# A change to a kernel

A Trainium2 kernel in raw Bass. Each change is traced through the code before it is run; then its result is given, and at the end why.

## The inputs

From the reference program:

~~~python
D_MODEL = 1024
BATCH = 1
SEQ = 1024
DEPTH = 1
CHUNK = 64
Q_BLOCK = 128
PLE_DIM = 256
D_FF = 4 * D_MODEL
EPS = 1e-6
GLA_HEADS = 4
GLA_DK = D_MODEL // 16
GLA_DV = D_MODEL // 8
GLA_GATE_RANK = 16
GLA_TAU = 16.0
GLA_WIDTH = GLA_HEADS * GLA_DV
MLA_HEADS = 8
MLA_NOPE = 64
MLA_ROPE = 32
MLA_V = 64
MLA_QK = MLA_NOPE + MLA_ROPE
MLA_Q_RANK = 256
MLA_KV_RANK = 128
MLA_WIDTH = MLA_HEADS * MLA_V
ROPE_THETA = 10000.0
D_MIX = GLA_WIDTH + MLA_WIDTH
IN_SPLITS = (GLA_HEADS * GLA_DK, GLA_HEADS * GLA_DK, GLA_WIDTH, GLA_GATE_RANK,
             GLA_WIDTH, MLA_Q_RANK, MLA_KV_RANK, MLA_ROPE)
D_IN = (GLA_HEADS * GLA_DK * 2 + GLA_WIDTH * 2 + GLA_GATE_RANK
        + MLA_Q_RANK + MLA_KV_RANK + MLA_ROPE)
CTX_LEN = 256
GRID_W = 64
N_MIXERS = 3
N_ATTN = (DEPTH + 2) // N_MIXERS
N_FNET = (DEPTH + 1) // N_MIXERS
N_RWKV = DEPTH // N_MIXERS
NORM_EPS = 1e-6
DA_HEADS = 8
DA_HEAD_DIM = D_MODEL // DA_HEADS // 2
ROPE_BASE = 10000.0
SUBLN_EPS = 1e-5
FN_GROUPS = 8
def setup_inputs(seed=0):
    out = dict(first_inputs(seed))
    for name, value in second_inputs(seed + 1).items():
        if name != "x":
            out[name + "_2"] = value
    return out
def setup_inputs(seed=0):
    import zlib
    import numpy as np
    out = dict(_drawn_inputs(seed))
    spreads = {}
    factors = {'gla_gate_b': 3.049,
     'mla_q_norm': 7.237,
     'mla_kv_norm': 3.843,
     'qk_norm_q': 6.832,
     'qk_norm_k': 6.745,
     'ple_norm': 4.795,
     'b_ple_gate': 4.874,
     'ctx_2': 8.0,
     'c_ctx_2': 7.507,
     'norm_gain_2': 8.0,
     'ada_b_2': 8.0,
     'final_gain_2': 7.722,
     'da_lam_q_2': 8.0,
     'da_lam_k_2': 8.0,
     'da_subln_gain_2': 22.15}
    for name, (base, spread) in spreads.items():
        noise = np.random.default_rng([zlib.crc32(name.encode()), seed]).standard_normal(out[name].shape)
        drawn = base * np.exp(spread * noise) if base else spread * noise
        out[name] = jnp.asarray(drawn.astype(out[name].dtype))
    for name, factor in factors.items():
        out[name] = (out[name] * factor).astype(out[name].dtype)
    return out
~~~

## The kernel

This version passes the check below. Parts that the changes do not touch are left out, as marked.

~~~python
from contextlib import ExitStack
import concourse.bass as bass
from concourse import mybir
F32 = mybir.dt.float32
F32R = mybir.dt.float32r
I32 = mybir.dt.int32
ALU = mybir.AluOpType
ACT = mybir.ActivationFunctionType
AX = mybir.AxisListType
P = 128
S = 1024
D = 1024
TT = S // P
KT = D // P
NCOL = 512
HALVES = S // NCOL
# ... lines 17 to 25 left out
SLOTS = 4
# ... lines 27 to 128 left out
class Weights:
    def __init__(self, chip, name, ctx, groups, done=None):
# ... lines 131 to 135 left out
        self.loaded = [c.sem(f"{name}_w_loaded{i}", ctx) for i in range(SLOTS)]
# ... lines 137 to 141 left out
        self.first = [sum(len(x) for x in groups[:g]) for g in range(len(groups) + 1)]
# ... lines 143 to 145 left out
    def load_chunk(self, sp, n):
# ... lines 147 to 150 left out
        for piece in (ap if isinstance(ap, list) else [ap]):
            w = piece.shape[1]
            sp.dma_start(self.stage[:, n % SLOTS, at:at + w], piece).then_inc(self.loaded[n % SLOTS], 16)
# ... lines 154 to 160 left out
    def split_hi(self, act, n):
        g, k, _ = self.chunks[n]
        act.wait_ge(self.loaded[n % SLOTS], 16 * self._loads(n))
# ... lines 164 to 193 left out
class GlaFirst:
# ... lines 195 to 198 left out
    def __init__(self, chip, ctx):
        c = chip
        self.c, self.nc = c, c.nc
        sb = lambda n, s, dt=F32: c.sb("gf_" + n, s, dt, ctx=ctx, side="right")
        sem = lambda n: c.sem("gf_" + n, ctx)
        UT, NQ = self.UT, self.NQ
        self.qk = sb("qk", [P, 2, 2, UT])
        self.diff = sb("diff", [P, 2, UT])
        self.glowT = sb("glowT", [GR, S])
        self.w2, self.gb = sb("w2", [GR, 2 * P]), sb("gb", [P, 2])
        self.reset, self.low, self.mag, self.b, self.expn = (sb(x, [P, UT]) for x in ("reset", "low", "mag", "b", "expn"))
        self.dec = sb("dec", [P, 2, 4])
        self.cond_in, self.cond = sb("cond_in", [P, KT, 2]), sb("cond", [P, KT, 32])
        with ExitStack() as up:
            up_sb = lambda n, s: c.sb("pp_" + n, s, F32R, ctx=up, side="right")
            self.cT = up_sb("cT_hi", [P, 2, 3, P]), up_sb("cT_lo", [P, 2, 3, P])
            self.wq = up_sb("wq_hi", [P, 2, 768]), up_sb("wq_lo", [P, 2, 768])
            self.wk = up_sb("wk_hi", [P, 1024]), up_sb("wk_lo", [P, 1024])
        self.qs, self.ks = sb("qs", [P, NQ + 1, UT]), sb("ks", [P, NQ + 1, UT])
        self.expo = sb("expo", [P, 2, UT])
        sb("expo_rest", [P, UT])
        self.q, self.k = self.qk[:, 0], self.qk[:, 1]
        (self.loaded, self.qk_loaded, self.reset_ready, self.gl_turned, self.gl_ready, self.pre_ready, self.mag_ready,
         self.low_ready, self.ln_ready, self.b_ready, self.diff_ready, self.exp_ready, self.q_used, self.k_used,
         self.act_done, self.dve_done, self.cond_loaded, self.cond_zero, self.cond_ready) = (
            sem(x) for x in ("loaded", "qk_loaded", "reset_ready", "gl_turned", "gl_ready", "pre_ready", "mag_ready",
                             "low_ready", "ln_ready", "b_ready", "diff_ready", "exp_ready", "q_used", "k_used",
                             "act_done", "dve_done", "cond_loaded", "cond_zero", "cond_ready"))
    def difference(self, slot, block_len, ref, sign=1):
        bb = self.b[:].rearrange("p (n t) -> p n t", t=block_len)
        rr = bb[:, :, ref:ref + 1].to_broadcast([P, self.UT // block_len, block_len])
        o = self.diff[:, slot].rearrange("p (n t) -> p n t", t=block_len)
        return self.nc.vector.tensor_tensor(o, bb, rr, ALU.subtract) if sign > 0 else \
            self.nc.vector.tensor_tensor(o, rr, bb, ALU.subtract)
    def turn_low(self, pe, half, bank, zc, ident):
        if half:
            pe.wait_ge(self.gl_ready, half)
        for i in range(4):
            last = self.nc.tensor.transpose(bank[0:GR, i * P:(i + 1) * P], zc[:, 4 * half + i, 0:GR], ident[:])
        last.then_inc(self.gl_turned, 1)
    def gates(self, pe, bank):
        pe.wait_ge(self.gl_ready, 2)
        pe.wait_ge(self.loaded, 32)
        self.nc.tensor.matmul(bank[:], self.w2[:, 0:P], self.glowT[:, 0:self.UT], start=True, stop=True)\
            .then_inc(self.pre_ready, 1)
    def low_out(self, act, half, bank):
        act.wait_ge(self.gl_turned, half + 1)
        self.nc.scalar.activation(self.glowT[:, half * NCOL:(half + 1) * NCOL], bank[0:GR, :], ACT.Copy)\
            .then_inc(self.gl_ready, 1)
    def logarithm(self, act, bank):
        act.wait_ge(self.pre_ready, 1)
        self.nc.scalar.activation(self.mag[:], bank[:], ACT.Abs, bias=self.gb[:, 0:1]).then_inc(self.mag_ready, 1)
        act.wait_ge(self.mag_ready, 1)
        self.nc.scalar.activation(self.mag[:], self.mag[:], ACT.Exp, scale=-1.0).then_inc(self.act_done, 1)
        act.wait_ge(self.act_done, 1)
        self.nc.scalar.activation(self.mag[:], self.mag[:], ACT.Ln, bias=1.0).then_inc(self.ln_ready, 1)
    def level(self, act, i):
        act.wait_ge(self.diff_ready, i + 1)
        if i == 2:
            act.wait_ge(self.q_used, 1)
            act.wait_ge(self.k_used, 1)
        self.nc.scalar.activation(self.diff[:, i % 2], self.diff[:, i % 2], ACT.Abs).then_inc(self.act_done, 1)
        act.wait_ge(self.act_done, 2 + i)
        self.nc.scalar.activation(self.expo[:, i % 2], self.diff[:, i % 2], ACT.Exp, scale=-1.0 / self.TAU)\
            .then_inc(self.exp_ready, 1)
    def both_signs(self, act):
        act.wait_ge(self.diff_ready, 4)
        act.wait_ge(self.q_used, 2)
        act.wait_ge(self.k_used, 2)
        self.nc.scalar.activation(self.expo[:, 1], self.diff[:, 1], ACT.Exp, scale=1.0 / self.TAU)\
            .then_inc(self.exp_ready, 1)
        self.nc.scalar.activation(self.expn[:], self.diff[:, 1], ACT.Exp, scale=-1.0 / self.TAU).then_inc(self.exp_ready, 1)
    def across(self, act):
        act.wait_ge(self.q_used, 3)
        act.wait_ge(self.k_used, 3)
        self.nc.scalar.activation(self.expo[:, 0], self.b[:], ACT.Exp, scale=1.0 / self.TAU).then_inc(self.exp_ready, 1)
        act.wait_ge(self.diff_ready, 5)
        act.wait_ge(self.q_used, 4)
        self.nc.scalar.activation(self.expo[:, 1], self.diff[:, 0], ACT.Exp, scale=1.0 / self.TAU)\
            .then_inc(self.exp_ready, 1)
    def decayed_query(self, dve, i, need, src):
        dve.wait_ge(self.exp_ready, need)
        self.nc.vector.tensor_tensor(self.qs[:, i], self.q[:, 0], src, ALU.mult).then_inc(self.q_used, 1)
# ... lines 282 to 292 stand in the diff
        dve.wait_ge(self.dve_done, 1)
        dve.wait_ge(self.reset_ready, 2)
        nc.vector.tensor_tensor_scan(self.b[:], self.reset[:], self.low[:], 0.0, ALU.mult, ALU.add).then_inc(self.b_ready, 1)
        dve.wait_ge(self.b_ready, 1)
        self.difference(0, 2 * self.LEVELS[0], self.LEVELS[0] - 1).then_inc(self.diff_ready, 1)
        self.difference(1, 2 * self.LEVELS[1], self.LEVELS[1] - 1).then_inc(self.diff_ready, 1)
    def upper_levels(self, dve):
        self.decayed_query(dve, 0, 1, self.expo[:, 0])
        self.difference(0, 2 * self.LEVELS[2], self.LEVELS[2] - 1).then_inc(self.diff_ready, 1)
        self.decayed_query(dve, 1, 2, self.expo[:, 1])
        self.difference(1, 16, 7).then_inc(self.dve_done, 1)
        dve.wait_ge(self.dve_done, 2)
        self.nc.vector.tensor_scalar(self.diff[:, 1], self.diff[:, 1], 80.0 * self.TAU, -80.0 * self.TAU, ALU.min, ALU.max)\
            .then_inc(self.diff_ready, 1)
    def lower_levels(self, dve):
        self.decayed_query(dve, 2, 3, self.expo[:, 0])
        self.difference(0, P, P - 1, -1).then_inc(self.diff_ready, 1)
        self.decayed_query(dve, 3, 4, self.expo[:, 1])
    def last_level(self, dve):
        dve.wait_ge(self.exp_ready, 6)
        self.nc.vector.tensor_copy(self.dec[:, 0], self.expo[:, 0].rearrange("p (c t) -> p c t", t=P)[:, :, P - 1])\
            .then_inc(self.dve_done, 1)
        self.decayed_query(dve, 4, 6, self.expo[:, 0])
def project_and_prepare(nc, chip, a, d, first):
    c = chip
    GW = 256
    ZW = GR + MQR + MKVR + MROPE
    QW = MH * MQK // 2
    KVW = MH * (MNOPE + MV) // 2
    TWO_PI_HI, TWO_PI_MID, TWO_PI_LO = 6.28125, 0.0019350051879882812, 3.0199159819e-07
    w_in = a["w_in"][0]
    g_low = GH * GDK * 2 + GH * GDV
    g_r = g_low + GR
    c_q = g_r + GH * GDV
    first_col = [None, 0, GW, g_r, g_r + GW, NCOL, NCOL + GW]
    GATE = (3, 4)
    FEATURE = (1, 2)
    GROUPS = len(first_col)
    outs = [(g, o) for g in range(GROUPS) for o in range(4 if g in FEATURE else TT)]
    halves_of = lambda g: 2 if g == 0 or g in FEATURE else 1
    slots = [(n, part) for n, (g, o) in enumerate(outs) for part in range(halves_of(g))]
    first_out = [min(n for n, (x, _) in enumerate(outs) if x == g) for g in range(GROUPS)]
    Z = 2 * TT
    START = 5
    PERIOD = 7
# ... lines 338 to 345 stand in the diff
    with ExitStack() as ctx:
        sb = lambda n, s, dt=F32: c.sb("pp_" + n, s, dt, ctx=ctx)
        sem = lambda n: c.sem("pp_" + n, ctx)
        free = c.H[:].rearrange("p a n -> p (a n)")
        zc = free[:, 0:TT * ZW].rearrange("p (t n) -> p t n", t=TT)
        at = TT * ZW
        nrm = free[:, at:at + 4 * MH * MQK].rearrange("p (b q h n) -> p b q h n", b=2, q=2, h=MH)
        w_f = free[:, at:at + 3 * 1024].rearrange("p (m n) -> p m n", m=3)
        at += 3 * 1024
        junk = free[:, at:at + 1280]
        with ExitStack() as early:
            rows = c.sb("pp_rows", [P, 4, D], ctx=early)
            scaled = c.sb("pp_scaled", [P, 2, D], ctx=early)
        qk_hi = sb("qk_hi", [MQK, 2, MH, P], F32R)
        qk_lo = sb("qk_lo", [MQK, 2, MH, P], F32R)
        ring = sb("ring", [P, RING, NCOL])
        gain_row = first.diff[:].rearrange("p a n -> p (a n)")
        x_mean, x_rstd = sb("x_mean", [P, TT]), sb("x_rstd", [P, TT])
        (cT_hi, cT_lo), (wq_hi, wq_lo), (wk_hi, wk_lo) = first.cT, first.wq, first.wk
        zjunk = sb("zjunk", [P, MQR])
        cn = sb("cn", [P, 2, 384])
        ss = sb("ss", [P, TT, 3])
        ssm = sb("ssm", [P, TT, 2])
        rstd = sb("rstd", [P, TT, 2])
        gc = sb("gc", [P, 3])
        gq, gk = sb("gq", [P, MQK]), sb("gk", [P, MQK])
        pos_i = sb("pos_i", [P, TT], I32)
        pos = sb("pos", [P, TT])
        freq = sb("freq", [P, 16])
        with ExitStack() as early:
            ang, t1, t2 = (c.sb(f"pp_{x}", [P, TT, 16], ctx=early) for x in ("ang", "t1", "t2"))
            turn_i = c.sb("pp_turn_i", [P, TT, 16], I32, ctx=early)
        v_lo = sb("v_lo", [P, MH, MV], F32R)
        cos, sin = sb("cos", [P, TT, 16]), sb("sin", [P, TT, 16])
        rop = sb("rop", [P, 2, 4, MH, 16])
        ssh, msh, rsh = sb("ssh", [P, 2, 2, MH]), sb("msh", [P, 2, 2, MH]), sb("rsh", [P, 2, 2, MH])
        v_hi = sb("v_hi", [P, MH, MV], F32R)
        stage = first.qk[:].rearrange("p a b n -> p (a b) n")
        piece_stage = stage.rearrange("p a (b n) -> p (a b) n", b=2)
        w_hi, w_lo = sb("w_hi", [P, KT, 2 * GW], F32R), sb("w_lo", [P, KT, 2 * GW], F32R)
        up_bank = c.banks("pp_up", ctx, 4)
        c_bank, turn_bank = c.banks("pp_turn", ctx, 2)
        p_bank = c.banks("pp_ps", ctx, 2)
        x_loaded = [sem(f"x_loaded{t}") for t in range(TT)]
        gain_loaded = sem("gain_loaded")
        x_squared, x_mean_ready, x_rstd_ready, x_scaled, x_turned, x_hi_ready, x_lo_ready = (
            sem(n) for n in ("x_squared", "x_mean_ready", "x_rstd_ready", "x_scaled", "x_turned", "x_hi_ready", "x_lo_ready"))
        z_loaded = [sem(f"z_loaded{i}") for i in range(SLOTS)]
        w_loaded = [sem(f"w_loaded{i}") for i in range(2 * SLOTS)]
        w_hi_ready, w_lo_ready = sem("w_hi_ready"), sem("w_lo_ready")
        result_ready, copied = sem("result_ready"), sem("copied")
        stored = [sem(f"stored{i}") for i in range(RING)]
        loaded, norm_gains_loaded = sem("loaded"), sem("norm_gains_loaded")
        u_loaded = [sem(f"u_loaded{n}") for n in range(3)]
        u_hi_ready, u_split = sem("u_hi_ready"), sem("u_split")
        dve_step, pool_step = sem("dve_step"), sem("pool_step")
        ss_ready, rstd_ready = sem("ss_ready"), sem("rstd_ready")
        c_scaled, c_turned, c_hi, c_lo = sem("c_scaled"), sem("c_turned"), sem("c_hi"), sem("c_lo")
        table_arg, table_ready = sem("table_arg"), sem("table_ready")
        up_q_ready, up_k_ready, norm_read = sem("up_q_ready"), sem("up_k_ready"), sem("norm_read")
        squares, head_ss, mean_ready, head_rstd, v_hi_ready, v_lo_ready = (
            sem(x) for x in ("squares", "head_ss", "mean_ready", "head_rstd", "v_hi_ready", "v_lo_ready"))
        roped, turned, hi_ready, lo_ready = sem("roped"), sem("turned"), sem("hi_ready"), sem("lo_ready")
        q_out, v_out = sem("q_out"), sem("v_out")
        block = ctx.enter_context(nc.Block())
        u_rows = [a["mla_w_uq"][0, 0:P, :], a["mla_w_uq"][0, P:2 * P, :], a["mla_w_ukv"][0]]
        u_dst = [(wq_hi[:, 0], wq_lo[:, 0]), (wq_hi[:, 1], wq_lo[:, 1]), (wk_hi[:], wk_lo[:])]
        tok_of = lambda t: slice(t * P, (t + 1) * P)
        def head_bank(t, m):
            return up_bank[0] if t == TT - 1 and m % 2 else turn_bank
        def x_bank(t, b):
            return up_bank[2 * (t % 2) + b] if t < 4 else turn_bank
        def turned_at(s):
            if s < 2:
                return [(s + 1, 0), (s + 1, 1)]
            t, b = divmod(s + 4, 2)
            return [(t, b)] if t < TT else []
        def squared_at(s):
            return s + 2 if s < 2 else s // 2 + 3 if s % 2 == 0 and s < 10 else None
        def width(g):
# ... lines 426 to 432 left out
        def result(n):
            g, o = outs[n]
            bank = p_bank[n % 2]
            if g in FEATURE:
                f, h = divmod(o, HALVES)
                return bank[:], ring[:, n % RING, :], d["gqk"][2 * (g - 1) + f, :, h * NCOL:(h + 1) * NCOL]
            name = "gr" if g in GATE else "gv"
            cols = slice((g - 3) % 2 * GW, (g - 3) % 2 * GW + GW)
            return bank[:, 0:GW], ring[:, n % RING, 0:GW], d[name][o][:, cols]
# ... lines 442 to 444 left out
        def _(sp):
# ... lines 446 to 464 left out
            sp.dma_start(gc[:, 0:2], a["mla_q_norm"][0].rearrange("(k p) -> p k", p=P)).then_inc(loaded, 16)
            sp.dma_start(gc[:, 2:3], a["mla_kv_norm"][0].rearrange("(k p) -> p k", p=P)).then_inc(loaded, 16)
            sp.dma_start(gq[:], a["qk_norm_q"].to_broadcast([P, MQK])).then_inc(loaded, 16)
            sp.dma_start(gk[:], a["qk_norm_k"].to_broadcast([P, MQK])).then_inc(loaded, 16)
            sp.dma_start(pos_i[:], a["positions"][0].rearrange("(t p) -> p t", p=P)).then_inc(loaded, 16)
            sp.dma_start(freq[:], a["inv_freq"].to_broadcast([P, 16])).then_inc(loaded, 16)
# ... lines 471 to 480 left out
            sp.dma_start(first.w2[:], a["gla_gate_w2"][0]).then_inc(first.loaded, 16)
            sp.dma_start(first.gb[:], a["gla_gate_b"][0].rearrange("(k p) -> p k", p=P)).then_inc(first.loaded, 16)
# ... lines 483 to 594 left out
        def _(act):
# ... lines 596 to 608 left out
            def take(n):
# ... lines 610 to 620 left out
                bank, held, _ = result(n)
                if n - first_out[1] >= RING:
                    act.wait_ge(stored[n % RING], 16 * stores_at(n - RING))
                nc.scalar.activation(held, bank, ACT.Silu if g in GATE else ACT.Copy,
# ... lines 625 to 627 left out
            def latents_high(t):
                act.wait_ge(loaded, 16 * 6)
                act.wait_ge(c_turned, t + 1)
                for j in range(3):
                    nc.scalar.activation(cT_hi[:, t % 2, j, :], c_bank[:, j * P:(j + 1) * P], ACT.Copy,
# ... lines 633 to 680 left out
            for s in range(STEPS):
# ... lines 682 to 713 left out
                if s in LOW_TURNS:
                    first.low_out(act, LOW_TURNS.index(s), c_bank)
                if s == CONDITION:
# ... lines 717 to 719 left out
                if s == LOGARITHM:
                    act.preload_act_table_set("natural_log_exp_and_others")
                    act.wait_ge(first.loaded, 32)
                    first.logarithm(act, c_bank)
                if s == UPPER:
# ... lines 725 to 727 left out
                if s == LOWER:
                    first.level(act, 2)
                    first.both_signs(act)
                if s == ACROSS:
# ... lines 732 to 738 left out
        def _(dve):
# ... lines 740 to 752 left out
            def latents_low(t):
                dve.wait_ge(c_hi, 3 * t + 3)
                for j in range(3):
                    nc.vector.scalar_tensor_tensor(
                        out=cT_lo[:, t % 2, j, :], in0=c_bank[:, j * P:(j + 1) * P], scalar=gc[:, j:j + 1],
# ... lines 758 to 785 left out
                steps[0] += 1
                dve.wait_ge(squares, 4 * t + 4)
                step(nc.vector.tensor_reduce(out=ssh[:, b, 1], in_=junk[:, 768:1280].rearrange("p (h n) -> p h n", h=MH),
                                             op=ALU.add, axis=AX.X))
                nc.vector.tensor_scalar(ssh[:, b, 1], ssh[:, b, 1], ss[:, t, 2:3], None, ALU.add).then_inc(head_ss, 1)
            def values_low(t):
                dve.wait_ge(v_hi_ready, 2 * t + 2)
                for g in range(2):
                    last = nc.vector.tensor_tensor(
                        v_lo[:, 4 * g:4 * g + 4, :],
                        up_bank[2 + g][:].rearrange("p (h n) -> p h n", h=4)[:, :, MNOPE:],
                        v_hi[:, 4 * g:4 * g + 4, :].bitcast(F32), ALU.subtract)
                last.then_inc(v_lo_ready, 1)
            def normed(t):
                b = t % 2
                dve.wait_ge(head_rstd, t + 1)
                rs = rsh[:, b]
                for g in range(2):
                    hs = slice(4 * g, 4 * g + 4)
                    nc.vector.tensor_tensor(nrm[:, b, 0, hs], up_bank[g][:, 0:QW].rearrange("p (h n) -> p h n", h=4),
                                            rs[:, 0, hs].unsqueeze(2).to_broadcast([P, 4, MQK]), ALU.mult)\
                        .then_inc(norm_read, 1)
                    nc.vector.tensor_tensor(nrm[:, b, 1, hs, 0:MNOPE],
                                            up_bank[2 + g][:].rearrange("p (h n) -> p h n", h=4)[:, :, 0:MNOPE],
                                            rs[:, 1, hs].unsqueeze(2).to_broadcast([P, 4, MNOPE]), ALU.mult)\
                        .then_inc(norm_read, 1)
                step(nc.vector.tensor_tensor(nrm[:, b, 1, :, MNOPE:],
                                             zc[:, t, 400:432].unsqueeze(1).to_broadcast([P, MH, MROPE]),
                                             rs[:, 1].unsqueeze(2).to_broadcast([P, MH, MROPE]), ALU.mult))
            def rope(t, q):
                b = t % 2
                g = (gq, gk)[q]
                x = nrm[:, b, q]
                dve.wait_ge(norm_read, 4 * t + 4)
                step(nc.vector.tensor_tensor(x, x, g[:].unsqueeze(1).to_broadcast([P, MH, MQK]), ALU.mult))
                x1, x2 = x[:, :, 64:80], x[:, :, 80:96]
                cs = cos[:, t].unsqueeze(1).to_broadcast([P, MH, 16])
                sn = sin[:, t].unsqueeze(1).to_broadcast([P, MH, 16])
                for m, (u, v) in enumerate(((x1, cs), (x2, sn), (x2, cs), (x1, sn))):
                    nc.vector.tensor_tensor(rop[:, b, m], u, v, ALU.mult).then_inc(dve_step, 1)
                steps[0] += 4
                dve.wait_ge(dve_step, steps[0])
                nc.vector.tensor_tensor(x1, rop[:, b, 0], rop[:, b, 1], ALU.subtract).then_inc(roped, 1)
                nc.vector.tensor_tensor(x2, rop[:, b, 2], rop[:, b, 3], ALU.add).then_inc(roped, 1)
            def low(t, m):
                q, g = divmod(m, 2)
                dve.wait_ge(hi_ready, 4 * t + m + 1)
                nc.vector.tensor_tensor(qk_lo[:, q, 4 * g:4 * g + 4, :],
                                        head_bank(t, m)[0:MQK].rearrange("p (h n) -> p h n", h=4),
                                        qk_hi[:, q, 4 * g:4 * g + 4, :].bitcast(F32), ALU.subtract).then_inc(lo_ready, 1)
            def scale_x(t):
                dve.wait_ge(x_rstd_ready, t + 1)
                nc.vector.scalar_tensor_tensor(out=scaled[:, t % 2], in0=rows[:, t % 4], scalar=x_rstd[:, t:t + 1],
                                               in1=gain_row, op0=ALU.mult, op1=ALU.mult).then_inc(x_scaled, 1)
            def x_low(t, b):
                dve.wait_ge(x_hi_ready, 2 * t + b + 1)
                nc.vector.tensor_tensor(c.Xlo.halves[b][:, :, tok_of(t)],
                                        x_bank(t, b)[:].rearrange("p (j n) -> p j n", j=4),
                                        c.Xhi.halves[b][:, :, tok_of(t)].bitcast(F32), ALU.subtract).then_inc(x_lo_ready, 1)
            dve.wait_ge(gain_loaded, 16)
            for t in range(4):
                scale_x(t)
                if t:
                    for b in range(2):
                        x_low(t - 1, b)
            dve.wait_ge(loaded, 16 * 6)
            tables()
            scale_x(4)
            for b in range(2):
                x_low(3, b)
            latents_scaled(0)
            x_low(4, 0)
            latents_scaled(1)
            x_low(4, 1)
            scale_x(5)
            latents_low(0)
            x_low(5, 0)
            scale_x(6)
            x_low(5, 1)
            dve.wait_ge(table_ready, 2)
# ... lines 866 to 871 stand in the diff
                if t >= 1:
                    low(t - 1, 0)
                if t < TT:
                    values_low(t)
                if t == 0:
                    x_low(6, 1)
                if t >= 1:
                    low(t - 1, 1)
# ... lines 880 to 886 stand in the diff
                    first.upper_levels(dve)
                if t == 0:
                    x_low(7, 0)
                if t + 1 < TT:
# ... lines 891 to 906 stand in the diff
        def _(pe):
            def project(s):
                n, part = slots[s]
                g, o = outs[n]
                parts = halves_of(g)
                bank = p_bank[n % 2][:, 0:NCOL if g in FEATURE else width(g)]
                if part == 0 and n >= 2:
                    pe.wait_ge(copied, n - 1)
                if g == 0:
                    pe.wait_ge(x_lo_ready, 2 * o + part + 1)
                for k in range(part * KT // parts, (part + 1) * KT // parts):
                    if o == 0:
                        pe.wait_ge(w_lo_ready, g * KT + k + 1)
                    cols = columns(g)
                    if g in FEATURE:
                        f, h = divmod(o, HALVES)
                        ws = slice(cols.start + f * P, cols.start + (f + 1) * P)
                        ah, al = w_hi[:, k, ws], w_lo[:, k, ws]
                        bh, bl = (x[:, k, h * NCOL:(h + 1) * NCOL] for x in (c.Xhi, c.Xlo))
                    else:
                        ah, al = (x[:, k, o * P:(o + 1) * P] for x in (c.Xhi, c.Xlo))
                        bh, bl = w_hi[:, k, cols], w_lo[:, k, cols]
                    nc.tensor.matmul(bank, ah, bh, start=k == 0, stop=False, skip_group_check=True)
                    nc.tensor.matmul(bank, ah, bl, start=False, stop=False, skip_group_check=True)
                    last = nc.tensor.matmul(bank, al, bh, start=False, stop=k == KT - 1, skip_group_check=True)
                if part == parts - 1:
                    last.then_inc(result_ready, 1)
            def turn_latents(t):
                pe.wait_ge(c_scaled, 2 * t + 2)
                if t:
# ... lines 937 to 942 stand in the diff
            def queries_up(t):
                pe.wait_ge(c_lo, 3 * t + 3)
                if t:
                    pe.wait_ge(norm_read, 4 * t)
                else:
                    pe.wait_ge(u_split, 3)
                    pe.wait_ge(x_lo_ready, 2 * 4)
                for g in range(2):
                    last = product(nc, up_bank[g][:, 0:QW],
                                   [((cT_hi[:, t % 2, k], cT_lo[:, t % 2, k]),
                                     (wq_hi[:, k, g * QW:(g + 1) * QW], wq_lo[:, k, g * QW:(g + 1) * QW]))
                                    for k in range(2)], QW)
                last.then_inc(up_q_ready, 1)
            def keys_up(t):
                if t:
                    pe.wait_ge(v_lo_ready, t)
                for g in range(2):
                    last = product(nc, up_bank[2 + g][:],
                                   [((cT_hi[:, t % 2, 2], cT_lo[:, t % 2, 2]),
                                     (wk_hi[:, g * KVW:(g + 1) * KVW], wk_lo[:, g * KVW:(g + 1) * KVW]))], KVW)
                last.then_inc(up_k_ready, 1)
            def turn(t, m):
                q, g = divmod(m, 2)
                pe.wait_ge(roped, 4 * t + 2 * (q + 1))
                read = 4 * t + m - (1 if t == TT - 1 and m else 0)
                pe.wait_ge(*((lo_ready, read) if read else (x_lo_ready, 2 * TT)))
                for h in range(4):
                    last = nc.tensor.transpose(head_bank(t, m)[0:MQK, h * P:(h + 1) * P], nrm[:, t % 2, q, 4 * g + h, :],
                                               c.ident[:])
                last.then_inc(turned, 1)
            def turn_x(t, b):
                pe.wait_ge(x_scaled, t + 1)
                if t in (2, 3):
                    pe.wait_ge(x_lo_ready, 2 * (t - 2) + b + 1)
                elif 2 * t + b > 8:
                    pe.wait_ge(x_lo_ready, 2 * t + b)
                for j in range(4):
                    last = nc.tensor.transpose(x_bank(t, b)[:, tok_of(j)], scaled[:, t % 2, tok_of(4 * b + j)], c.ident[:])
                last.then_inc(x_turned, 1)
            for b in range(2):
                turn_x(0, b)
            for s in range(STEPS):
                if s < len(slots):
                    project(s)
                for t, b in turned_at(s):
                    turn_x(t, b)
                if s >= START:
                    t, r = piece(s)
                    if r == 0 and t < TT:
                        queries_up(t)
                    if r == 1 and t < TT:
                        keys_up(t)
                    if r == 4 and t + 1 < TT:
                        turn_latents(t + 1)
                    if r in (2, 3, 5, 6) and t >= 1:
                        turn(t - 1, (2, 3, 5, 6).index(r))
                if s in LOW_TURNS:
                    if s == LOW_TURNS[0]:
                        pe.wait_ge(c_lo, 3 * (TT - 1))
                    first.turn_low(pe, LOW_TURNS.index(s), c_bank, zc, c.ident)
                if s == GATES:
                    first.gates(pe, c_bank)
def gated_linear_attention(nc, chip, a, d, first):
    c = chip
    CH = 4
    UT = first.UT
    UNITS = [(h, p) for h in range(TT // CH) for p in range(GH // 2)]
    LEVELS, TAU, NQ = first.LEVELS, first.TAU, first.NQ
    CHUNKS = len(UNITS) * CH
    MOD_AT = 2
    BLOCKS = ([(0, 0, P, 0, P)] + [(1, at, 64, 0, 64) for at in range(0, P, 64)] +
              [(NQ - 1, at, 32, 0, 32) for at in range(0, P, 32)] + [(2, at, 16, 16, 16) for at in range(0, P, 32)])
    with ExitStack() as ctx:
        sb = lambda n, s, dt=F32: c.sb("gla_" + n, s, dt, ctx=ctx)
        sem = lambda n: c.sem("gla_" + n, ctx)
        qs, ks = (first.qs, sb("qs", [P, NQ + 1, UT])), (first.ks, sb("ks", [P, NQ + 1, UT]))
        q, k = (first.q, sb("q", [P, 2, UT])), (first.k, sb("k", [P, 2, UT]))
        ada_row = sb("ada_row", [P, 2, NCOL])[0:2]
        expo = first.expo
        with ExitStack() as later:
# ... lines 1023 to 1026 left out
        glowT, w2, gb = first.glowT, first.w2, first.gb
        gain = sb("gain", [P, 1])
        causal = sb("causal", [P, P])
        reset, low, mag, b, diff, expn, dec = (first.reset, first.low, first.mag, first.b, first.diff, first.expn, first.dec)
# ... lines 1031 to 1049 left out
        pre_ready = first.pre_ready
        act_step, dve_step, pool_step = sem("act_step"), sem("dve_step"), sem("pool_step")
        mag_ready, low_ready, ln_ready, b_ready = first.mag_ready, first.low_ready, first.ln_ready, first.b_ready
# ... lines 1053 to 1143 left out
        def _(act):
# ... lines 1145 to 1150 left out
            def prep(u, part):
                h, p = UNITS[u]
                if part == 0:
                    act.wait_ge(pre_ready, u + 1)
                    if u:
                        act.wait_ge(b_ready, u)
                    nc.scalar.activation(mag[:], banks[0][:], ACT.Abs, bias=gb[:, p:p + 1]).then_inc(mag_ready, 1)
                    act.wait_ge(mag_ready, u + 1)
# ... lines 1159 to 1225 left out
        def _(dve):
# ... lines 1227 to 1232 left out
            def prep(u, part):
# ... lines 1234 to 1240 left out
                if part == 0:
                    dve.wait_ge(mag_ready, u + 1)
                    nc.vector.tensor_scalar(low[:], banks[0][:], gb[:, p:p + 1], 0.0, ALU.add, ALU.min)\
                        .then_inc(low_ready, 1)
                    dve.wait_ge(low_ready, u + 1)
                    dve.wait_ge(ln_ready, u + 1)
                    step(nc.vector.tensor_tensor(low[:], low[:], mag[:], ALU.subtract))
                    if u:
                        dve.wait_ge(exp_ready, 7 * u)
                    nc.vector.tensor_tensor_scan(b[:], reset[:], low[:], 0.0, ALU.mult, ALU.add).then_inc(b_ready, 1)
# ... lines 1251 to 1349 left out
        def _(pe):
            def gates(u):
                h, p = UNITS[u]
                if u:
                    pe.wait_ge(low_ready, u)
                if u >= 3:
                    pe.wait_ge(lo_ready, 2 * (u - 2))
                nc.tensor.matmul(banks[0][:], w2[:, p * P:(p + 1) * P], glowT[:, h * UT:(h + 1) * UT],
                                 start=True, stop=True).then_inc(pre_ready, 1)
# ... lines 1359 to 1405 left out
            def out(u, hd):
                pe.wait_ge(o_done, (u + 1) * CH)
                ahead = min(u + 3, len(UNITS))
                pe.wait_ge(mag_ready, ahead)
                pe.wait_ge(low_ready, ahead)
# ... lines 1411 to 1451 left out
def latent_attention(nc, chip, a, d):
# ... lines 1453 to 1457 left out
    G = U // 2
# ... lines 1459 to 1472 left out
    def products(g):
        r = 2 * g % PER
        out = []
        for base, place, keys in ((W, 0, QT - r), (0, QT - r, r + 2)):
            for j in range(keys):
                skip = P if j == keys - 1 else 0
                for low in (False, True):
                    out.append((slice(base + skip, base + W), j, place + j, skip, low, j == 0 and not low))
        return out
    with ExitStack() as ctx:
# ... lines 1483 to 1559 left out
        def _(pe):
# ... lines 1561 to 1598 left out
            def values(n):
# ... lines 1600 to 1610 left out
                for cols, j, place, skip, low, first in (todo[cut:] if half else todo[:cut]):
                    if low:
# ... lines 1613 to 1682 left out
        def _(dve):
# ... lines 1684 to 1691 left out
            def low(u, i):
# ... lines 1693 to 1704 left out
            for n in STEPS:
                if 0 <= n + 2 < U:
                    row_min(n + 2, 1)
                if 0 <= n < U:
                    low(n, 0)
                    low(n, 1)
                if n + 3 < U:
                    row_min(n + 3, 0)
                if 0 <= n < U:
                    low(n, 2)
# ... lines 1715 to 1722 left out
def residual_to_differential(nc, chip, a, d):
    c = chip
    G = D_FF // NCOL
    FT = NCOL // P
    PK = 2
    UP, DOWN = FT * HALVES, TT * HALVES
    UPS, DOWNS, GATES = G * UP, G * DOWN, HALVES * TT
# ... lines 1730 to 1767 left out
    with ExitStack() as ctx:
# ... lines 1769 to 1800 left out
        loaded = [sem(f"loaded{i}") for i in range(SLOTS)]
# ... lines 1802 to 1877 left out
        def _(sp):
            def load(n):
                if n >= SLOTS:
                    sp.wait_ge(w_lo_ready, n - SLOTS + 1)
                sp.dma_start(stage[:, n % SLOTS], rows(n)).then_inc(loaded[n % SLOTS], 16)
# ... lines 1883 to 2018 left out
        def _(act):
            def split(n):
                act.wait_ge(loaded[n % SLOTS], 16 * (n // SLOTS + 1))
# ... lines 2022 to 2162 left out
        def _(dve):
# ... lines 2164 to 2225 left out
            def gated(n):
# ... lines 2227 to 2234 left out
                if n + 2 < GATES:
# ... lines 2236 to 2249 left out
            for n in range(GATES):
# ... lines 2251 to 2276 left out
            def low(n):
# ... lines 2278 to 2285 left out
            for n in range(N):
                if n - 1 in rope_index:
                    low(n - 1)
                if n in rope_index:
                    rotate(n)
                elif has_low[n]:
                    low(n)
        @block.tensor
        def _(pe):
# ... lines 2295 to 2304 left out
            def by_tile(bank, t, slot, signal, first=None):
                product(nc, bank[:], [((c.Xhi[:, k, tok_of(t)], c.Xlo[:, k, tok_of(t)]),
# ... lines 2307 to 2383 left out
            for n in range(GATES):
                project(n)
                if n + 3 < GATES:
# ... lines 2387 to 2390 left out
            def result(n):
# ... lines 2392 to 2400 left out
                elif n in (1, 3, 4):
                    pe.wait_ge(logit_ready, GATES - 2 + (1, 3, 4).index(n))
                elif n in (2, 5):
                    pe.wait_ge(mul_ready, GATES - 1 + (2, 5).index(n))
# ... lines 2405 to 2428 left out
def differential_attention(nc, chip, a, d):
# ... lines 2430 to 2439 left out
    with ExitStack() as ctx:
# ... lines 2441 to 2596 left out
        def _(dve):
# ... lines 2598 to 2616 left out
            def low(n, i):
# ... lines 2618 to 2630 left out
            for n in STEPS:
                if 0 <= n + 2 < N:
                    row_min(n + 2, 1)
                if 0 <= n < N:
                    low(n, 0)
                    low(n, 1)
# ... lines 2637 to 2642 left out
                if 0 <= n < N:
                    low(n, 2)
def head_norm_project(nc, chip, a, d, out):
# ... lines 2646 to 2654 left out
    with ExitStack() as ctx:
# ... lines 2656 to 2851 left out
        def _(dve):
# ... lines 2853 to 2869 left out
            def low(n):
# ... lines 2871 to 2875 left out
            def add(n):
# ... lines 2877 to 2879 left out
                bank = banks[n % QT2][:]
                nc.vector.tensor_tensor(bank, bank, gate[:, cols], ALU.mult).then_inc(gated, 1)
                dve.wait_ge(gated, n + 1)
                nc.vector.tensor_tensor(c.H[:, t, cols], c.H[:, t, cols], bank, ALU.add).then_inc(added, 1)
# ... lines 2884 to 2889 left out
            for h in range(DH):
# ... lines 2891 to 2893 left out
                if h:
                    low(h - 1)
            low(DH - 1)
# ... lines 2897 to 2908 left out
            low(DH)
            add(QT2 + 3)
            for h in range(2, DH):
# ... lines 2912 to 2914 left out
                low(DH + h - 1)
            low(N - 1)
# ... lines 2917 to 2948 left out
        first = GlaFirst(c, held)
# ... lines 2950 to 2997 left out
~~~

## The check

Each version is built for the chip and then run in the instruction-level simulator with its race detector on. The run must end, and the outputs must be finite and agree with the reference within bounds. A version can fail by a data race, a semaphore race, a deadlock, NaN or inf, wrong values, a read of memory that it has not written, or a refusal by the build. The simulator fills memory that was never written with NaN and refuses most reads of bytes that still belong to an earlier tile. The race detector takes semaphore waits and drains, with what follows from them, as order. Queue order serves between TensorE's matmuls and transposes, except in the row-tile case below; on another engine it does not order a compute instruction's write after an earlier compute instruction's read, whatever the distance. It also counts as data races, when nothing orders them, two engines on one PSUM bank and 32-partition quadrant, reads included; two matmuls from different row tiles of one tiling mode into one bank and quadrant; and two Pool instructions in which different Q7 cores both read or both write the same 16 partitions, the cores being counted from each operand's start partition. A wait on an engine's compute instruction covers its earlier compute instructions. Most reads of SBUF or PSUM bytes last written under another tensor's name are refused, padding included.

## Change 1, to the kernel above

~~~diff
--- before.py
+++ after.py
@@ -282,11 +282,13 @@
     def decayed_key(self, pool, i, need, src):
         pool.wait_ge(self.exp_ready, need)
         self.nc.gpsimd.tensor_tensor(self.ks[:, i], self.k[:, 0], src, ALU.mult).then_inc(self.k_used, 1)
-    def running_sum(self, dve, bank):
+    def gate_low(self, dve, bank):
+        dve.wait_ge(self.loaded, 32)
+        dve.wait_ge(self.pre_ready, 1)
+        self.nc.vector.tensor_scalar(self.low[:], bank[:], self.gb[:, 0:1], 0.0, ALU.add, ALU.min)\
+            .then_inc(self.low_ready, 1)
+    def running_sum(self, dve):
         nc = self.nc
-        dve.wait_ge(self.loaded, 32)
-        dve.wait_ge(self.mag_ready, 1)
-        nc.vector.tensor_scalar(self.low[:], bank[:], self.gb[:, 0:1], 0.0, ALU.add, ALU.min).then_inc(self.low_ready, 1)
         dve.wait_ge(self.low_ready, 1)
         dve.wait_ge(self.ln_ready, 1)
         nc.vector.tensor_tensor(self.low[:], self.low[:], self.mag[:], ALU.subtract).then_inc(self.dve_done, 1)
@@ -338,8 +340,8 @@
     STEPS = START + 1 + PERIOD * (TT + 1)
     RING = 4
     LOAD_FIRST = 56
-    LOW_TURNS, GATES = (47, 48), 49
-    CONDITION, LOGARITHM, UPPER, LOWER, ACROSS = 47, 50, 57, 60, 62
+    LOW_TURNS, GATES = (46, 47), 48
+    CONDITION, LOGARITHM, UPPER, LOWER, ACROSS = 47, 49, 57, 61, 65
     def piece(s):
         i = s - START
         return (-1, 4) if i == 0 else divmod(i - 1, PERIOD)
@@ -866,6 +868,8 @@
             for t in range(TT + 1):
                 if t < TT:
                     sums_of(t)
+                if t == TT - 2:
+                    first.gate_low(dve, c_bank)
                 if t == 0:
                     x_low(6, 0)
                     scale_x(7)
@@ -880,7 +884,7 @@
                 if t < TT:
                     normed(t)
                 if t == TT - 2:
-                    first.running_sum(dve, c_bank)
+                    first.running_sum(dve)
                 if t == TT - 1:
                     dve.wait_ge(first.qk_loaded, 32)
                     dve.wait_ge(up_k_ready, TT)
@@ -891,16 +895,16 @@
                     latents_low(t + 1)
                 if t == 0:
                     x_low(7, 1)
+                if t == TT:
+                    first.last_level(dve)
                 if t >= 1:
                     low(t - 1, 2)
                     low(t - 1, 3)
                 if t < TT:
                     rope(t, 0)
-                    if t == TT - 1:
-                        first.lower_levels(dve)
                     rope(t, 1)
                 if t == TT - 1:
-                    first.last_level(dve)
+                    first.lower_levels(dve)
                 if t + 2 < TT:
                     latents_scaled(t + 2)
         @block.tensor
@@ -937,6 +941,7 @@
                     pe.wait_ge(c_lo, 3 * t)
                 if t == TT - 1:
                     pe.wait_ge(first.low_ready, 1)
+                    pe.wait_ge(first.mag_ready, 1)
                 for j in range(3):
                     last = nc.tensor.transpose(c_bank[:, j * P:(j + 1) * P], cn[:, t % 2, j * P:(j + 1) * P], c.ident[:])
                 last.then_inc(c_turned, 1)
~~~

### Trace

1. The diff in order.
 - Hunk 1: `running_sum(dve, bank)` is split. `gate_low` waits `loaded` 32 and `pre_ready` 1, reads the bank, writes `low`, and raises `low_ready`. `running_sum(dve)` keeps the remainder. The wait `mag_ready` 1 on the DVE is gone.
 - Hunk 2: `LOW_TURNS` (47, 48) becomes (46, 47), `GATES` 49 becomes 48, `LOGARITHM` 50 becomes 49, `LOWER` 60 becomes 61, `ACROSS` 62 becomes 65. `CONDITION` and `UPPER` stay.
 - Hunk 3: `first.gate_low(dve, c_bank)` comes after `sums_of(6)`.
 - Hunk 4: `running_sum(dve)` loses its bank argument.
 - Hunk 5: `last_level` moves to t = 8 before `low(7, 2)`. `lower_levels` moves to after `rope(7, 1)`.
 - Hunk 6: `turn_latents(7)` also waits `mag_ready` 1.

2. Step numbers. `piece(s)` is `divmod(s - 6, 7)`. So s = 45 is (5, 4), 46 is (5, 5), 47 is (5, 6), 48 is (6, 0), 49 is (6, 1), 52 is (6, 4), 57 is (7, 2), 61 is (7, 6), and 65 is (8, 3). STEPS = 5 + 1 + 63 = 69, so s = 65 is reached.

3. Low turns. At s = 45 PE runs `turn_latents(6)`. At s = 46 it runs `turn_low(0)` after `pe.wait_ge(c_lo, 3 * (TT - 1))`, which is 21. That is met by `latents_low(6)`, issued by the DVE in iteration t = 5, and `latents_low(6)` waits `c_hi` 21. ACT's `low_out(0)` at s = 46 waits `gl_turned` 1, so `latents_high(6)` must come before it in ACT's queue. The place of that call is in left-out lines (682 to 713). Those lines precede `if s in LOW_TURNS` within a step, so a call at remainder 4 or 5 is early enough and one at remainder 6 would be a cycle. The printed lines do not settle this.

4. Bank ownership across the turns. `turn_low(1)` at s = 47 waits `gl_ready` 1, which ACT's read of half 0 raises. `gates` at s = 48 waits `gl_ready` 2, so both ACT copies have read `c_bank` and `glowT` is written. It also waits `loaded` 32 for `w2`. The matmul raises `pre_ready` to 1. This chain closes.

5. Who reads `c_bank` after `pre_ready` 1?
 - ACT, s = 49: `act.wait_ge(self.pre_ready, 1)`, then `activation(self.mag[:], bank[:], ACT.Abs, ...)`, which raises `mag_ready`.
 - DVE, t = 6: `dve.wait_ge(self.pre_ready, 1)`, then `tensor_scalar(self.low[:], bank[:], ...)`, which raises `low_ready`.
 Both operands are the whole bank on all 128 partitions, hence the same bank in all four quadrants. In the version above, `dve.wait_ge(self.mag_ready, 1)` put the DVE read after the ACT read. The Trainium skill's PSUM page states that ScalarE and VectorE on one bank and quadrant at once collide, reads against reads included, and corrupt the data.

6. Is there an order in the direction DVE then ACT? `logarithm` waits `pre_ready`, its own `mag_ready`, and `act_done`. Its caller adds `first.loaded` 32. None of these is raised by the DVE's `gate_low`. `low_ready` is waited on by the DVE itself in `running_sum` and by PE in `turn_latents(7)` at s = 52, both later. No printed line gives this direction.

7. Is there an order ACT then DVE through another semaphore? The DVE comes to `gate_low` after `sums_of(6)`, which waits `squares` 4*6 + 4 = 28. A wait on an ACT compute instruction covers that engine's earlier compute instructions, so if the last square of tile 6 stood behind the Abs in ACT's queue, the reads would be ordered. The fourth square needs `up_k_ready` 7, raised by `keys_up(6)` at PE's s = 49. ACT's piece work for a step stands in lines 682 to 713, ahead of `if s == LOGARITHM`. If ACT handles the key squares at remainder 1, as PE produces them, they are queued before the Abs at s = 49 and `squares` 28 says nothing about it. If ACT handles them at remainder 2 (s = 50), the Abs is covered. The call is left out. The first placement agrees with the order on the DVE, where `sums_of(t)` precedes `low(t - 1, 0)`, the partner of PE's turn at remainder 2.

8. `turn_latents(7)` overwrites `c_bank` at s = 52. It waits `low_ready` 1 and now `mag_ready` 1. Formerly `low_ready` implied `mag_ready`; the added wait covers the Abs once the two reads are parallel. It keeps PE off the bank while either reader runs, but it does not order the two readers with each other.

9. `running_sum`: `low_ready` 1 and `ln_ready` 1 precede the subtraction into `low`, and `dve_done` 1 precedes the scan. The write of `low` and its read on the DVE have a semaphore between them. `gb` is covered by `loaded` 32. This closes.

10. The moved levels. The exp counts are 1 and 2 from the upper levels, 3 from `level(2)`, 4 and 5 from `both_signs`, and 6 and 7 from `across`. At s = 61 ACT needs `diff_ready` 4 and `q_used` 2, both from `upper_levels`, which still runs earlier. `lower_levels` waits `exp_ready` 3 and 4. Its overwrite of `diff[:, 0]` follows `exp_ready` 3, which covers ACT's last read of that slot. Is there a cycle with `across` at s = 65? It needs `q_used` 3 and 4 and `diff_ready` 5, all in `lower_levels` at t = 7. `last_level` at t = 8 waits `exp_ready` 6 before `low(7, 2)`. PE's `turn(7, 2)` is at s = 67, behind the point where ACT issues `across`, and `across` waits on no PE result. The printed lines show no cycle. The Pool's `k_used` calls are left out.

11. `dec[:, 0]` and query 4 still read `expo[:, 0]` after `exp_ready` 6, and `across` writes only `expo[:, 1]` next. No reader of `expo[:, 0]` is overtaken.

12. Weighing. The hidden place of `latents_high` (step 3) leaves a smaller chance of a deadlock. The stronger finding is step 5: ACT's Abs and the DVE's `tensor_scalar` both read all of `c_bank` gated only by the same `pre_ready` 1, and the only possible rescue is an incidental one through `squares`. The forecast is a PSUM bank conflict between the two reads, reported as a data race.

Verdict before the run: it fails with a data race (chance of passing: 14 in 100).

### Result

The version failed with a data race.

~~~text
PsumBankConflict: PSUM bank conflict (core 0): DVE READ(pp_turn0) and the earlier Activation READ(pp_turn0) both use PSUM bank 4, partitions 0-31, and nothing orders them: the earlier instruction is Activation instruction #249 and engine DVE is only synchronized with Activation instructions through #246.
Prior Instruction I-1112 : ACT Activation wait:S[gf_pre_ready]>=1 out=[dt.float32@gf_mag_set:[[512, 128], [1, 512]]] in=[dt.float32@pp_turn0_set:[[512, 128], [1, 512]], dt.float32@gf_gb_set:[[2, 128], [1, 1]], 1, 0] func=ActivationFunctionType.Abs  update:S[gf_mag_ready]++1
Current Instruction I-1698 : DVE TensorScalarPtr wait:S[gf_pre_ready]>=1 out=[dt.float32@gf_low_set:[[512, 128], [1, 512]]] in=[dt.float32@pp_turn0_set:[[512, 128], [1, 512]], dt.float32@gf_gb_set:[[2, 128], [1, 1]], 0] op0=AluOpType.add reverse0=False op1=AluOpType.min reverse1=False apply_transpose=False is_tensor_scalar_addr=False is_scalar_tensor_tensor=False is_tensor_tensor_scan=False negate_second_output=False  update:S[gf_low_ready]++1
~~~

## Trying a fix

Step 5 found this fault: the Abs, #249, and the DVE's `tensor_scalar`, I-1698, read `c_bank` (pp_turn0, bank 4) under the same `gf_pre_ready` 1. The DVE knows Activation only through #246, so step 7's rescue fails. `logarithm` must wait for `low_ready` 1.

~~~diff
--- before.py
+++ after.py
@@ -248,4 +248,5 @@
     def logarithm(self, act, bank):
         act.wait_ge(self.pre_ready, 1)
+        act.wait_ge(self.low_ready, 1)
         self.nc.scalar.activation(self.mag[:], bank[:], ACT.Abs, bias=self.gb[:, 0:1]).then_inc(self.mag_ready, 1)
         act.wait_ge(self.mag_ready, 1)
~~~

The Abs now follows the DVE read, so the bank has one reader at a time, and `turn_latents(7)` still waits for both. A cycle is unlikely: what the DVE knew of Activation ended at #246, before the Abs. The DVE's next rise of `low_ready`, in `gated_linear_attention`, follows a later `mag_ready`. The remaining risk is a second fault in the moved levels or the unprinted `latents_high` call. Chance of passing: 85 in 100.

The patched version passed the check.

The run confirms that ordering the Abs after `gate_low`'s read ends the conflict and closes no cycle; the patched version was not run on a chip. It cures the fault and keeps the early `gate_low` and the moved levels. It gives up the overlap of the two bank reads. In `turn_latents(7)` the `mag_ready` wait now implies the `low_ready` wait beside it. The opposite order, a `mag_ready` wait in `gate_low`, is another place to mend.

## Why change 1 failed

The deciding rule is that two engines on one PSUM bank and quadrant need an order, reads included. It comes from the check and from the Trainium skill's PSUM page, which reports error 1004 and mostly wrong data for a ScalarE read colliding with a VectorE read on trn2.

Before the change, `dve.wait_ge(self.mag_ready, 1)` in `running_sum` kept the two readers apart. A chip run in which they overlap would be harmed. This kernel on a chip: not run.

The trace in hindsight. The forecast before the first run was right, and by the reported cause. Step 5 decided it, step 6 ruled out the opposite order, and step 7 weighed the one incidental rescue, `squares`.

Steps 3 and 7 rested on left-out lines: the places of `latents_high` and of the ACT squares. The message settles step 7 against the rescue; that its bound on Activation comes from `squares` is likely, not printed. The patched version keeps the moved steps and levels, so the deadlock doubts of steps 3 and 10 do not come about in the simulator. It has no second fault that the check reports.

To carry over. When a consumer's wait is moved from another reader's semaphore back to the producer's, check whether the dropped wait also kept ScalarE and VectorE apart on one PSUM bank and quadrant, since two reads collide as well.
